# A change to a kernel

A Trainium2 kernel in raw Bass. Each change is traced through the code before it is run; then its result is given, and at the end why.

## The inputs

From the reference program:

~~~python
D_MODEL = 1024
BATCH = 1
SEQ = 256
DEPTH = 2
HEAD_DIM = 64
ROPE_THETA = 10000.0
EPS = 1e-6
SWA_WIDTH = D_MODEL // 2
SWA_Q_HEADS = SWA_WIDTH // HEAD_DIM
SWA_KV_HEADS = SWA_Q_HEADS // 4
SWA_GROUP = SWA_Q_HEADS // SWA_KV_HEADS
WINDOW = 128
BLOCK = 128
DIFF_V_DIM = 2 * HEAD_DIM
DIFF_WIDTH = D_MODEL - SWA_WIDTH
DIFF_HEADS = DIFF_WIDTH // DIFF_V_DIM
MIX_WIDTH = SWA_WIDTH + DIFF_WIDTH
COL_QA = SWA_Q_HEADS * HEAD_DIM
COL_KA = SWA_KV_HEADS * HEAD_DIM
COL_VA = SWA_KV_HEADS * HEAD_DIM
COL_QD = DIFF_HEADS * 2 * HEAD_DIM
COL_KD = DIFF_HEADS * 2 * HEAD_DIM
COL_VD = DIFF_HEADS * DIFF_V_DIM
IN_COLS = COL_QA + COL_KA + COL_VA + COL_QD + COL_KD + COL_VD
SPLITS = [COL_QA, COL_QA + COL_KA, COL_QA + COL_KA + COL_VA,
          COL_QA + COL_KA + COL_VA + COL_QD,
          COL_QA + COL_KA + COL_VA + COL_QD + COL_KD]
D_FF = 3584
N_EXPERTS = 8
TOP_K = 2
MOE_ROWS = 256
N_DENSE = (DEPTH + 1) // 2
N_MOE = DEPTH // 2
N_MOD = 6
def setup_inputs(seed: int = 0) -> dict:
    key = jax.random.key(seed)
    ks = jax.random.split(key, 24)
    f32 = jnp.float32
    nrm = lambda k, shape, s: jax.random.normal(k, shape, f32) * s
    D, F, E = D_MODEL, D_FF, N_EXPERTS
    return {
        "x": nrm(ks[0], (BATCH, SEQ, D), 1.0),
        "c": nrm(ks[1], (BATCH, D), 1.0),
        "positions": jnp.broadcast_to(jnp.arange(SEQ, dtype=jnp.int32)[None, :], (BATCH, SEQ)),
        "ada_w": nrm(ks[2], (DEPTH, D, N_MOD * D), D ** -0.5),
        "ada_b": nrm(ks[3], (DEPTH, N_MOD * D), 0.02),
        "norm_mix_g": 1.0 + nrm(ks[4], (DEPTH, D), 0.02),
        "norm_ffn_g": 1.0 + nrm(ks[5], (DEPTH, D), 0.02),
        "w_in": nrm(ks[6], (DEPTH, D, IN_COLS), D ** -0.5),
        "w_out": nrm(ks[7], (DEPTH, MIX_WIDTH, D), MIX_WIDTH ** -0.5),
        "sink": nrm(ks[8], (DEPTH, SWA_Q_HEADS), 0.5),
        "lam_q1": nrm(ks[9], (DEPTH, HEAD_DIM), 0.1),
        "lam_k1": nrm(ks[10], (DEPTH, HEAD_DIM), 0.1),
        "lam_q2": nrm(ks[11], (DEPTH, HEAD_DIM), 0.1),
        "lam_k2": nrm(ks[12], (DEPTH, HEAD_DIM), 0.1),
        "subln_g": 1.0 + nrm(ks[13], (DEPTH, DIFF_V_DIM), 0.02),
        "ffn_w_gate": nrm(ks[14], (N_DENSE, D, F), D ** -0.5),
        "ffn_w_up": nrm(ks[15], (N_DENSE, D, F), D ** -0.5),
        "ffn_w_down": nrm(ks[16], (N_DENSE, F, D), F ** -0.5),
        "router_w": nrm(ks[17], (N_MOE, D, E), D ** -0.5),
        "moe_w_gate": nrm(ks[18], (N_MOE, E, D, F), D ** -0.5),
        "moe_w_up": nrm(ks[19], (N_MOE, E, D, F), D ** -0.5),
        "moe_w_down": nrm(ks[20], (N_MOE, E, F, D), F ** -0.5),
        "final_g": 1.0 + nrm(ks[21], (D,), 0.02),
    }
def setup_inputs(seed=0):
    import zlib
    import numpy as np
    out = dict(_drawn_inputs(seed))
    spreads = {}
    factors = {'norm_mix_g': 2.72,
     'sink': 64.0,
     'lam_q1': 4.274,
     'lam_q2': 2.974,
     'subln_g': 3.343,
     'final_g': 7.581}
    for name, (base, spread) in spreads.items():
        noise = np.random.default_rng([zlib.crc32(name.encode()), seed]).standard_normal(out[name].shape)
        drawn = base * np.exp(spread * noise) if base else spread * noise
        out[name] = __import__('jax').numpy.asarray(drawn.astype(out[name].dtype))
    for name, factor in factors.items():
        out[name] = (out[name] * factor).astype(out[name].dtype)
    return out
~~~

## The kernel

This version passes the check below. Parts that the changes do not touch are left out, as marked.

~~~python
import math
from contextlib import ExitStack
import numpy as np
import concourse.bass as bass
from concourse import mybir
ALU = mybir.AluOpType
ACT = mybir.ActivationFunctionType
AX_X = mybir.AxisListType.X
F32 = mybir.dt.float32
F32R = mybir.dt.float32r
I32 = mybir.dt.int32
U32 = mybir.dt.uint32
# ... lines 13 to 15 left out
DEPTH = 2
# ... lines 17 to 41 left out
ADA_CHUNKS = 12
RING = 3
ADA_FIRST = 4
ADA_LATER = [[(layer, n) for n in range(ADA_FIRST, ADA_CHUNKS)] for layer in range(DEPTH)]
ADA_STEP = [0, 1, 2, 3, 4, 5, 6, 7]
# ... lines 47 to 51 left out
FF_BASE = [b + OUT_PARTS for b in OUT_BASE]
UNITS = 16
PAIRS = UNITS // 2
IN_ORDER = [(0, 0), (1, 0), (0, 1), (1, 1)] + [(c, t) for c in range(2, IN_CHUNKS) for t in range(NT)]
OUT_ORDER = [(0, 0), (1, 0), (0, 1), (1, 1)]
OUT_BANK = {(0, 0): 2, (1, 0): 4, (0, 1): 3, (1, 1): 5}
# ... lines 58 to 85 left out
def loaded(s, p):
# ... lines 87 to 101 left out
def plan_ring():
    loads, holder, plan = [0] * RING, [None] * RING, {}
    def put(name, slot, holds):
        plan[name] = (slot, holder[slot], loads[slot] + 16)
        loads[slot] += 16
        holder[slot] = holds
    def mixer(layer, at):
# ... lines 109 to 111 left out
        for i, (of, n) in enumerate(ADA_LATER[layer]):
            put(("ada", of, n), (at + IN_CHUNKS + 1 + i) % RING, ("ada", ADA_CHUNKS * of + n + 1))
# ... lines 114 to 118 left out
    for c, dmas in enumerate((2, 2, 1)):
        loads[c] += 16 * dmas * NB
        holder[c] = ("split", FF_BASE[0] + PARTS * (NB - 1) + 2 * c + 2)
    for (of, n), slot in zip(ADA_DENSE, ADA_DENSE_SLOT):
        put(("ada", of, n), slot, ("ada", ADA_CHUNKS * of + n + 1))
# ... lines 124 to 126 left out
def build(nc, x_in, c_in, positions, inv_freq, ada_w, ada_b, mix_g, ffn_g, w_in, w_out, sink,
# ... lines 128 to 130 left out
    with ExitStack() as ctx:
# ... lines 132 to 193 left out
        before = place("before", [P, P], F32)
# ... lines 195 to 267 left out
        ps = ctx.enter_context(nc.psum_tensor("ps", [P, 8, 512], F32))
        def sem(name):
            return ctx.enter_context(nc.semaphore(name))
        w_loaded = [sem(f"w_loaded{i}") for i in range(RING)]
# ... lines 272 to 277 left out
        ada_used, mod_ready, cols_ps, cols_ready = sem("ada_used"), sem("mod_ready"), sem("cols_ps"), sem("cols_ready")
# ... lines 279 to 327 left out
        ] + [(lamv[:, i, :], lam.rearrange("l n -> (l n)").partition_broadcast(P))
             for i, lam in enumerate((lam_q1, lam_k1, lam_q2, lam_k2))]
# ... lines 330 to 380 left out
        def _(sp):
            def free(holder):
# ... lines 383 to 385 left out
                if what == "ada":
                    sp.wait_ge(ada_used, value)
# ... lines 388 to 390 left out
            def load(name, dst, src):
                slot, holder, _ = plan[name]
                free(holder)
                sp.dma_start(dst, src).then_inc(w_loaded[slot], 16)
            def ada(chunks):
                for layer, n in chunks:
                    slot = plan[("ada", layer, n)][0]
                    load(("ada", layer, n), W[:, slot, :].rearrange("p (k n) -> p k n", k=2),
                         ada_v[layer, n // 4, n % 4])
            def columns_in(layer):
                for c in range(IN_CHUNKS):
                    n = 512 if c < IN_CHUNKS - 1 else 256
                    slot = plan[("in", layer, c)][0]
                    load(("in", layer, c), W[:, slot, 0:KD * n].rearrange("p (k n) -> p k n", k=KD),
                         in_v[layer, :, :, 512 * c:512 * c + n])
            def columns_out(layer, c):
                slot = plan[("out", layer, c)][0]
                load(("out", layer, c), W[:, slot, :].rearrange("p (k n) -> p k n", k=KD),
                     out_v[layer, :, :, 512 * c:512 * c + 512])
            def mixer(layer):
                columns_in(layer)
                columns_out(layer, 0)
                ada(ADA_LATER[layer])
                columns_out(layer, 1)
            def dense():
                gate_v, up_v, down_v = dense_v
                with sp.Fori(0, NB) as j:
                    for c in range(2):
# ... lines 419 to 422 left out
                        for g, view in enumerate((gate_v, up_v)):
                            src = view[0, bass.ds(j, 1), :, 4 * c:4 * c + 4, :]
                            sp.dma_start(dst[:, :, g, :], src.rearrange("b p k n -> p (b k) n")).then_inc(
                                w_loaded[c], 16)
# ... lines 427 to 430 left out
                    sp.dma_start(W[:, 2, :].rearrange("p (k n) -> p k n", n=D),
                                 src.rearrange("b p k n -> p (b k) n")).then_inc(w_loaded[2], 16)
            def load_gate_up(e, n, p):
# ... lines 434 to 436 left out
                for g, view in enumerate((moe_gate_v, moe_up_v)):
# ... lines 438 to 449 left out
            def first_free(r):
                if r < 2:
                    sp.wait_ge(ada_used, 2 * ADA_CHUNKS)
# ... lines 453 to 459 left out
            def slot(s, e, before, first=False):
# ... lines 461 to 466 left out
                for n in range(NPH):
# ... lines 468 to 476 left out
                    for d, p in enumerate(DOWN_AT[n]):
# ... lines 478 to 495 left out
            sp.wait_ge(ada_used, ADA_CHUNKS)
# ... lines 497 to 499 left out
            slot(0, 0, None, True)
            with sp.Fori(0, N_EXP - 1) as s:
                slot(s + 1, s + 1, s)
            sp.wait_ge(table_ready, 1)
            with sp.Fori(0, MAX_OVER) as o:
                used = sp.value_load(table[0:1, 1, bass.ds(o, 1)], min_val=0, max_val=1)
                with sp.If(used > 0):
                    prior = sp.value_load(table[0:1, 0, bass.ds(o, 1)], min_val=0, max_val=N_EXP - 1)
                    e = sp.value_load(table[0:1, 0, bass.ds(o + 1, 1)], min_val=0, max_val=N_EXP - 1)
                    slot(o + N_EXP, e, prior)
# ... lines 510 to 518 left out
        def _(pool):
# ... lines 520 to 536 left out
            def norm(n):
                for i, t in enumerate(tiles_of(n)):
# ... lines 539 to 541 left out
            def spread_gate(layer, which):
                r, done = 1 + which, (gate_mix, gate_ff)[which]
                pool.wait_ge(mod_ready, 3 * layer + r + 1)
# ... lines 545 to 576 left out
        def _(act):
# ... lines 578 to 585 left out
            def high(q, wslot, hslot, off, n, loaded, freed):
                act.wait_ge(w_loaded[wslot], loaded)
# ... lines 588 to 608 left out
                    src = turned_rows(n, i)
                else:
                    act.wait_ge(tr_copied, copied(n, i))
                    src = tmp_part(i)
                act.activation(token_part(hTh, i), src, ACT.Copy).then_inc(tr_hi, 1)
            def straight_part(kind, layer, c, h):
                q, wslot, hslot, off, n, freed = list(straight_parts(kind, layer, c))[h]
                high(q, wslot, hslot, off, n, plan[(kind, layer, c)][2], freed)
            def attention(layer):
                for m in range(0, QK_TILES // 2, 2):
                    act.wait_ge(qkT_ps, 7 * layer + m + 1)
                    act.activation(qkT[:, 2 * m:2 * m + 2, :], ps[:, 2, :].rearrange("p (m n) -> p m n", m=2),
                                   ACT.Copy).then_inc(qkT_even, 1)
                for j in range(PAIRS + 2):
                    if j in (5, 9):
                        t = j // 4 - 1
                        act.wait_ge(o_done, PAIRS * layer + 4 * t + 2)
                        for h in range(N_DIFF):
                            at = WIN_WIDTH + h * P
                            act.activation(qk[:, t, h * P:h * P + P], xn[:, t, at:at + P], ACT.Square,
                                           accum_out=ssq_d[:, N_DIFF * t + h:N_DIFF * t + h + 1]).then_inc(dsq_done, 1)
                    if j >= 2:
                        for i in range(2 * j - 4, 2 * j - 2):
                            u, par = UNITS * layer + i, i % 2
                            n = 4 if pair(i) < 4 else 2
                            act.wait_ge(pt_ps, u + 1)
                            if i >= 2:
                                act.wait_ge(o_ps, u - 1)
                            act.activation(PT[:, par, 0:n, :], ps[:, 3, 0:n * P].rearrange("p (k n) -> p k n", k=n),
                                           ACT.Copy).then_inc(pt_done, 1)
                    if j == PAIRS:
                        turned_high(3 * layer + 1, 0)
                        turned_high(3 * layer + 1, 1)
                    if j < PAIRS:
                        u, q, par = PAIRS * layer + j, j % 4, j % 2
                        act.wait_ge(max_done, u + 1)
                        for n in range(4):
                            e = act.activation(E[:, par, n, :], score_rows(par)[:, n, :], ACT.Exp,
                                               bias=negm[:, q, n:n + 1], scale=SCALE, accum_out=sums[:, q, n:n + 1])
                        if pair(2 * j) < 4:
                            e = act.activation(sinke[:, q, :], sinkm[:, q, :], ACT.Exp)
                        e.then_inc(exp_done, 1)
            def high_part(base, loads, b, i):
                per = 32 if i < 4 else 16
                high(None, i // 2, i // 2, (i % 2) * PART, PART,
                     b * per + (loads[i // 2] + per), b * PARTS + (base + i - 5))
            def dense():
                base, nu = FF_BASE[0], 4
                part = lambda b, i: high_part(base, plan["dense"], b, i)
                def silu(b, i):
                    if i < nu - 1:
                        act.wait_ge(gu_ps, b * (nu - 1) + (i + 1))
                    else:
                        act.wait_ge(parts_used, b * PARTS + (base + 4))
                    act.activation(sg[:, i % 2, :], ps[:, 4 + i % 2, 0:HB], ACT.Silu).then_inc(silu_done, 1)
                def turned(b, i, one_bank):
                    act.wait_ge(at_ps, b * nu + (i + 1))
                    act.activation(aTh[:, i % 2, :, :], turn_bank(i, one_bank).rearrange("p (k n) -> p k n", k=2),
                                   ACT.Copy).then_inc(at_hi, 1)
                def first():
                    part(0, 4)
                    silu(0, 0)
                    part(0, 5)
                    turned(0, 0, False)
                    turned_high(2, 2)
                    turned_high(2, 3)
                    silu(0, 1)
                    turned(0, 1, False)
                    silu(0, 2)
                    after(0)
                def after(b):
                    part(b + 1, 0)
# ... lines 681 to 688 stand in the diff
                    part(b, 5)
                    silu(b, 0)
                    for i in range(1, nu - 1):
                        turned(b, i - 1, one_bank)
                        silu(b, i)
                def last():
                    b = NB - 1
                    before_last_units(b, True)
                    square(2, 0)
                    turned(b, nu - 2, True)
                    silu(b, nu - 1)
                    straight_part("in", 1, 0, 0)
                    turned(b, nu - 1, True)
                    turned_high(3, 0)
                    turned_high(3, 1)
                    straight_part("in", 1, 0, 1)
                first()
                act.dma_start(x_rows.rearrange("s p n -> p s n"),
                              fing[:].unsqueeze(1).broadcast_to([P, N_SLOT + 1, D])).then_inc(rows_filled, 16)
                act.dma_start(y_rows[N_EXP - 1:].rearrange("s p n -> p s n"),
                              fing[:].unsqueeze(1).broadcast_to([P, MAX_OVER + 1, D])).then_inc(rows_filled, 16)
                with act.Fori(0, NB - 2) as j:
                    before_last_units(j + 1, False)
                    after(j + 1)
                last()
            def chunk_high(s, p):
                act.wait_ge(m_loaded[RAW_OF[p]], loaded(s, p))
                value = taken_earlier(s, p, HIGH_OF)
                if value is None:
                    act.wait_ge(parts_used, OUT_BASE[1] + (4 if p else 2))
                else:
                    act.wait_ge(m_used, value)
                act.activation(raw_hi[HIGH_OF[p]][:], raw[RAW_OF[p]][:], ACT.Copy).then_inc(m_hi, 1)
            def act_turned(f, wide):
                n = wide // P
                act.wait_ge(m_at_ps, f)
                act.activation(maTh[:, 0:n, :], ps[:, 6:8, :].rearrange("p b (j n) -> p (b j) n", n=P)[:, 0:n, :],
                               ACT.Copy).then_inc(m_at_hi, 1)
            def affine(n, ks):
                if 0 in ks:
                    act.wait_ge(turned_ps, n + (-1))
                for k in ks:
                    a = act.activation(xsT[:, k, P:], ps[:, 6 + k // 4, (k % 4) * P:(k % 4) * P + P], ACT.Identity,
                                       bias=modc[:, 1, 3, k:k + 1], scale=A[:, 1, 1, k:k + 1])
                if KD - 1 in ks:
                    a.then_inc(xs_ready, 1)
            def first_input():
                for half in range(2):
                    act.wait_ge(gather_ps, half + 1)
                    ks = slice(4 * half, 4 * half + 4)
                    for k in range(4 * half, 4 * half + 4):
                        a = act.activation(xsT[:, k, P:], ps[:, 6 + half, (k % 4) * P:(k % 4) * P + P], ACT.Identity,
                                           bias=modc[:, 1, 3, k:k + 1], scale=A[:, 1, 1, k:k + 1])
                    if half:
                        a.then_inc(xs_ready, 1)
                        act.wait_ge(xs_ready, 1)
                    else:
                        a.then_inc(first_hi, 1)
                        act.wait_ge(first_hi, 1)
                    act.activation(hTh[:, ks, 0:P], xsT[:, ks, P:], ACT.Copy).then_inc(slot_hi if half else first_hi, 1)
            def input_high(n):
                act.wait_ge(xs_ready, n)
                act.activation(hTh[:, :, 0:P], xsT[:, :, P:], ACT.Copy).then_inc(slot_hi, 1)
            def slot(s, first=False):
                def silu(n):
                    u = WIDE[n] // HU
                    act.wait_ge(m_used, taken(s, GU_AT[n][-1]))
                    act.activation(m_sg[:, 0:u, :], ps[:, 2:2 + u, 0:HU], ACT.Silu).then_inc(m_silu, 1)
                if not first:
                    chunk_high(s, 0)
                    chunk_high(s, 1)
                    chunk_high(s, 2)
# ... lines 761 to 865 left out
            slot(0, True)
            with act.Fori(0, N_EXP - 1) as s:
                slot(s + 1)
            act.wait_ge(table_ready, 1)
            with act.Fori(0, MAX_OVER) as o:
                used = act.value_load(table[0:1, 1, bass.ds(o, 1)], min_val=0, max_val=1)
                with act.If(used > 0):
                    slot(o + N_EXP)
# ... lines 874 to 878 left out
        def _(dve):
# ... lines 880 to 933 left out
            def mod_round(layer, r):
                dve.wait_ge(ada_used, ADA_CHUNKS * layer + 4 * r + 4)
                dve.wait_ge(bias_loaded, 256 if layer else 128 if r else 64)
                bank = 7 if (layer, r) == (1, 0) else 2
                dve.tensor_tensor(modrow[:, r, :], ps[:, bank, :], modrow[:, r, :], ALU.add).then_inc(mod_ready, 1)
            def mod_columns(n):
                dve.wait_ge(cols_ps, n + 1)
                for layer, r, bank in COLUMN_ROUNDS[n]:
                    i = dve.tensor_copy(modc[:, layer, 2 * r:2 * r + 2, :].rearrange("p a (b i) -> p (a b) i", i=4),
                                        ps[:, bank, :].rearrange("p (i g x) -> p g i x", g=4, x=32)[:, :, :, 0])
# ... lines 944 to 965 left out
            def turned_copy(n, i):
# ... lines 967 to 971 left out
                for kk in range(4):
                    kd = 4 * q + kk
                    a = dve.tensor_scalar(tmp_part(i)[:, kk, :], turned_rows(n, i)[:, kk, :], A[:, layer, f, kd:kd + 1],
# ... lines 975 to 981 left out
            def rope(layer, c, t):
# ... lines 983 to 990 left out
                bank = ps[:, j % 4, :]
                last = None
                for col, heads, tile in ROPE_GROUPS[c]:
                    if last is not None:
                        then(last)
                    src = bank[:, col:col + heads * HEAD].rearrange("p (h a n) -> p h a n", h=heads, a=2)
# ... lines 997 to 1012 left out
                for col, n, to in V_GROUPS[c]:
                    last = dve.tensor_copy(v[:, t, to:to + n], bank[:, col:col + n])
# ... lines 1015 to 1060 left out
                                          rec[:, q, 0:2].unsqueeze(2).broadcast_to([P, 2, P]), ALU.mult)
                i.then_inc(o_done, 1)
            def attention(layer):
                for m in range(1, QK_TILES // 2, 2):
                    dve.wait_ge(qkT_ps, 7 * layer + m + 1)
                    dve.tensor_copy(qkT[:, 2 * m:2 * m + 2, :],
                                    ps[:, 3, :].rearrange("p (m n) -> p m n", m=2)).then_inc(qkT_odd, 1)
                for j in range(PAIRS + 3):
                    if j < PAIRS:
                        maxima(layer, j)
                    if 1 <= j <= PAIRS:
                        probabilities(layer, j - 1)
                    if j >= 3:
                        head_out(layer, j - 3)
                    if j == PAIRS + 1:
                        turned_low(3 * layer + 1, 0)
                        turned_low(3 * layer + 1, 1)
                    if j in (5, 9):
                        t = j // 4 - 1
                        dve.wait_ge(dsq_done, N_DIFF * (NT * layer + t + 1))
                        four = slice(N_DIFF * t, N_DIFF * t + N_DIFF)
                        dve.tensor_scalar(ms_d[:, four], ssq_d[:, four], 1.0 / P, EPS, ALU.mult,
                                          ALU.add).then_inc(dms_done, 1)
                    if j in (6, 10):
                        t = j // 4 - 1
                        dve.wait_ge(drstd_done, NT * layer + t + 1)
                        for h in range(N_DIFF):
                            o = xn[:, t, WIN_WIDTH + h * P:WIN_WIDTH + h * P + P]
                            n = N_DIFF * t + h
                            dve.scalar_tensor_tensor(out=o, in0=o, scalar=rstd_d[:, n:n + 1],
                                                     in1=subgs[:, layer, :], op0=ALU.mult,
                                                     op1=ALU.mult).then_inc(mix_done, 1)
                    for c, (of, n) in enumerate(ADA_LATER[layer]):
                        if n % 4 == 3 and ADA_STEP[c] + 1 == j:
                            mod_round(of, n // 4)
            def mixed(layer, n):
                c, t = OUT_ORDER[n]
                if t == 0:
                    dve.wait_ge(wo_ps, OUT_CHUNKS * layer + c + 1)
                else:
                    dve.wait_ge(parts_used, OUT_BASE[layer] + 2 * c + 2)
                cols = slice(512 * c, 512 * c + 512)
                then(dve.tensor_tensor(tmp_row[:, n % 2, :], ps[:, OUT_BANK[(c, t)], :], gate[:, 0, cols], ALU.mult))
                dve.tensor_tensor(x[:, t, cols], x[:, t, cols], tmp_row[:, n % 2, :], ALU.add).then_inc(x_mixed, 1)
            def low_part(base, b, i):
                low(b * PARTS + (base + i), i // 2, i // 2, (i % 2) * PART, PART)
            def dense():
                base, nu = FF_BASE[0], 4
                part = lambda b, i: low_part(base, b, i)
                def gated(b, i):
                    dve.wait_ge(silu_done, b * nu + (i + 1))
                    dve.tensor_tensor(act_sb[:, i % 2, :], sg[:, i % 2, :], ps[:, 4 + i % 2, HB:2 * HB],
                                      ALU.mult).then_inc(act_done, 1)
                def turned(b, i, one_bank):
                    dve.wait_ge(at_hi, b * nu + (i + 1))
                    dve.tensor_tensor(aTl[:, i % 2, :, :], turn_bank(i, one_bank).rearrange("p (k n) -> p k n", k=2),
                                      aTh[:, i % 2, :, :].bitcast(F32), ALU.subtract).then_inc(at_lo, 1)
                def first():
                    gated(0, 0)
                    part(0, 4)
                    turned_copy(2, 2)
                    turned(0, 0, False)
                    turned_copy(2, 3)
                    turned_low(2, 2)
                    turned_low(2, 3)
                    gated(0, 1)
                    part(0, 5)
                    turned(0, 1, False)
                    gated(0, 2)
                    after(0)
                def after(b):
# ... lines 1132 to 1139 stand in the diff
                    part(b, 4)
                    part(b, 5)
                    gated(b, 0)
                    for i in range(1, nu - 1):
                        turned(b, i - 1, one_bank)
                        gated(b, i)
                def last():
                    b = NB - 1
                    before_last_units(b, True)
                    dense_out(0)
                    mod_round(1, 0)
                    mean_square(2, 0)
                    turned(b, nu - 2, True)
                    normal(2, 0)
                    gated(b, nu - 1)
                    mod_columns(2)
                    turned_copy(3, 0)
                    turned(b, nu - 1, True)
                    turned_copy(3, 1)
                    turned_low(3, 0)
                    low_of("in", 1, 0, 0)
                    turned_low(3, 1)
                    low_of("in", 1, 0, 1)
                first()
                with dve.Fori(0, NB - 2) as j:
                    before_last_units(j + 1, False)
                    after(j + 1)
                last()
            def chunk_low(s, p):
                r, h = RAW_OF[p], HIGH_OF[p]
                dve.wait_ge(m_hi, taken(s, p))
                dve.tensor_tensor(raw_lo[r][:], raw[r][:], raw_hi[h][:].bitcast(F32), ALU.subtract).then_inc(m_lo, 1)
            def act_turned(f, wide):
                n = wide // P
                dve.wait_ge(m_at_hi, f)
                dve.tensor_tensor(maTl[:, 0:n, :], ps[:, 6:8, :].rearrange("p b (j n) -> p (b j) n", n=P)[:, 0:n, :],
                                  maTh[:, 0:n, :].bitcast(F32), ALU.subtract).then_inc(m_at_lo, 1)
            def gated_output(s, used):
                dve.wait_ge(m_used, used)
                dve.wait_ge(y_stored, s * 16 + 16)
                dve.tensor_tensor(ysb[:].rearrange("p (h n) -> p h n", h=2), ps[:, 0:2, :],
                                  gate[:, 1, :].rearrange("p (h n) -> p h n", h=2), ALU.mult).then_inc(y_ready, 1)
            def slot(s, first=False):
                def gated(n):
                    u = WIDE[n] // HU
                    dve.wait_ge(m_silu, s * NPH + (n + 1))
                    dve.tensor_tensor(m_act[:].rearrange("p (u n) -> p u n", n=HU)[:, 0:u, :], m_sg[:, 0:u, :],
                                      ps[:, 2:2 + u, HU:2 * HU], ALU.mult).then_inc(m_act_done, 1)
                if not first:
                    chunk_low(s, 0)
                    chunk_low(s, 1)
                    chunk_low(s, 2)
                    act_turned(s * NPH, WIDE[3])
                chunk_low(s, 3)
                if first:
                    rows_of_tokens()
                else:
                    chunk_low(s, 4)
                chunk_low(s, 5)
                gated(0)
                chunk_low(s, 6)
                chunk_low(s, 7)
                act_turned(s * NPH + 1, WIDE[0])
                if not first:
                    gated_output(s + (-1), taken(s, SKIPPED))
                for p in (8, 9, 10):
                    chunk_low(s, p)
                gated(1)
                for p in (11, 12, 13):
                    chunk_low(s, p)
                act_turned(s * NPH + 2, WIDE[1])
# ... lines 1211 to 1406 left out
            dve.tensor_tensor(rwl[:], rw[:], rwh[:].bitcast(F32), ALU.subtract).then_inc(rw_lo, 1)
            normal(1, 0)
            mixed(0, 2)
            mod_columns(1)
            low_part(FF_BASE[0], 0, 2)
            turned_copy(2, 0)
            turned_copy(2, 1)
            turned_low(2, 0)
            turned_low(2, 1)
            mixed(0, 3)
            low_part(FF_BASE[0], 0, 3)
            mean_square(1, 1)
            normal(1, 1)
            dense()
            dense_out(1)
            low_of("in", 1, 1, 0)
            mean_square(2, 1)
            normal(2, 1)
            low_of("in", 1, 1, 1)
            turned_copy(3, 2)
            turned_copy(3, 3)
            turned_low(3, 2)
            turned_low(3, 3)
            projected(1)
            attention(1)
            straight("out", 1, 1)
            dve.wait_ge(gate_mix, 8 * 16 * DEPTH)
            mixed(1, 0)
            turned_low(4, 2)
            turned_low(4, 3)
            mixed(1, 1)
            mean_square(3, 0)
            normal(3, 0)
            mixed(1, 2)
            mod_columns(3)
            turned_copy(5, 0)
            turned_copy(5, 1)
            turned_low(5, 0)
            turned_low(5, 1)
            mixed(1, 3)
            logits(0)
            mean_square(3, 1)
            chosen_of(0)
            normal(3, 1)
            turned_copy(5, 2)
            turned_copy(5, 3)
            turned_low(5, 2)
            turned_low(5, 3)
            logits(1)
            chosen_of(1)
            places()
            chunk_low(0, 0)
            dve.memset(done_mark[:], 0.0).then_inc(y_stored, 16)
            dve.wait_ge(gate_ff, 8 * 16 * DEPTH)
            first_input(0)
            chunk_low(0, 1)
            first_input(1)
            chunk_low(0, 2)
            slot(0, True)
            expert_table()
            shares()
            split_weights()
            with dve.Fori(0, N_EXP - 1) as s:
                slot(s + 1)
            dve.wait_ge(table_ready, 1)
            with dve.Fori(0, MAX_OVER) as o:
                used = dve.value_load(table[0:1, 1, bass.ds(o, 1)], min_val=0, max_val=1)
                with dve.If(used > 0):
                    slot(o + N_EXP)
            extra = dve.value_load(table[0:1, 1, MAX_OVER:MAX_OVER + 1], min_val=0, max_val=MAX_OVER)
            last_down(extra + N_EXP)
            dve.wait_ge(late_loaded, 32)
# ... lines 1479 to 1497 stand in the diff
                    for i in range(4):
                        mm = pe.transpose(ps[:, bank, i * P:i * P + P], modrow[:, r, i * P:i * P + P], ident[:])
                mm.then_inc(cols_ps, 1)
            def turn_rows_of(n, i):
                t, q = i // 2, i % 2
                pe.wait_ge(xn_done, {0: 0, 2: 2, 3: 4, 5: 6}[n] + t + 1) if n % 3 != 1 else None
                for kk in range(4):
                    at = (4 * q + kk) * P
                    mm = pe.transpose(turned_rows(n, i)[:, kk, :], xn[:, t, at:at + P], ident[:])
                mm.then_inc(tr_ps, 1)
            def wait_part(q):
                pe.wait_ge(hi_done, q + 1)
                pe.wait_ge(lo_done, q + 1)
            def three(dst, stat_hi, stat_lo, hi, lo, start, stop):
                pe.matmul(dst, stat_hi, hi, start=start, stop=False, skip_group_check=True)
                pe.matmul(dst, stat_hi, lo, start=False, stop=False, skip_group_check=True)
                return pe.matmul(dst, stat_lo, hi, start=False, stop=stop, skip_group_check=True)
            def project(kind, layer, c, t, ks=range(KD)):
                n = 3 * layer + (1 if kind == "out" else 0)
                parts = list(straight_parts(kind, layer, c))
                hslot, width = parts[0][2], parts[0][4] // 4
                hi, lo = (h[:, 0:KD * width].rearrange("p (k n) -> p k n", k=KD) for h in halves(hslot))
                bank = OUT_BANK[(c, t)] if kind == "out" else IN_ORDER.index((c, t)) % 4
                if kind == "in":
                    j = IN_ORDER.index((c, t))
                    if j >= 4 and 0 in ks:
                        pe.wait_ge(rope_done, 2 * IN_CHUNKS * layer + j - 3)
                tok = slice(t * P, t * P + P)
                for k in ks:
                    if t == 0 and k % 4 == 0:
                        wait_part(parts[k // 4][0])
                    if c == 0 and k % 4 == 0:
                        pe.wait_ge(tr_lo, TURNS * n + 2 * t + k // 4 + 1)
                    mm = three(ps[:, bank, 0:width], hTh[:, k, tok], hTl[:, k, tok], hi[:, k, :], lo[:, k, :],
                               k == 0, k == KD - 1)
                    if t and k % 4 == 3:
                        mm.then_inc(parts_used, 1)
                if t == 0 and KD - 1 in ks:
                    mm.then_inc(proj_ps if kind == "in" else wo_ps, 1)
            def attention(layer):
                pe.wait_ge(rope_done, 2 * IN_CHUNKS * (layer + 1))
                for m in range(QK_TILES // 2):
                    if m >= 2:
                        s, per = (qkT_even, 4) if m % 2 == 0 else (qkT_odd, 3)
                        pe.wait_ge(s, per * layer + m // 2)
                    for h in range(2):
                        for t in range(NT):
                            mm = pe.transpose(ps[:, 2 + m % 2, h * SEQ + t * P:h * SEQ + t * P + P],
                                              qk[:, t, (2 * m + h) * P:(2 * m + h) * P + P], ident[:])
                    mm.then_inc(qkT_ps, 1)
                pe.wait_ge(qkT_even, 4 * layer + 4)
                pe.wait_ge(qkT_odd, 3 * layer + 3)
                def scores_of(j):
                    u, par, t = PAIRS * layer + j, j % 2, j // 4
                    if j >= 2:
                        pe.wait_ge(exp_done, u - 1)
                    for e in range(2):
                        m = pair(2 * j + e)
                        for h in range(2):
                            if m < 4:
                                q_tile, k_tile = m, 4 + (m // 2 + h) % 2
                            else:
                                q_tile, k_tile = 2 + m, 6 + m
                            rows = slice(HEAD * h, HEAD * h + HEAD)
                            mm = pe.matmul(ps[:, 4 + 2 * par + h, e * SEQ:e * SEQ + SEQ],
                                           qkT[rows, q_tile, t * P:t * P + P], qkT[rows, k_tile, :],
                                           start=True, stop=True)
                    mm.then_inc(s_ps, 1)
                def turn_probs(i):
                    u, j = UNITS * layer + i, i // 2
                    pe.wait_ge(probs_done, PAIRS * layer + j + 1)
                    if i:
                        pe.wait_ge(pt_done, u)
                    for n in range(4 if pair(i) < 4 else 2):
                        mm = pe.transpose(ps[:, 3, n * P:n * P + P],
                                          E[:, j % 2, 2 * (n // 2) + i % 2, (n % 2) * P:(n % 2) * P + P], ident[:])
                    mm.then_inc(pt_ps, 1)
                def values(i):
                    u, j, m = UNITS * layer + i, i // 2, pair(i)
                    pe.wait_ge(pt_done, u + 1)
                    if j >= 2:
                        pe.wait_ge(o_done, PAIRS * layer + j - 1)
                    for h in range(2 if m < 4 else 1):
                        width = HEAD if m < 4 else P
                        col = (m // 2) * HEAD if m < 4 else P + (m - 4) * P
                        to = (i % 2) * P + h * width
                        for kt in range(NT):
                            mm = pe.matmul(ps[:, j % 2, to:to + width], PT[:, i % 2, 2 * h + kt, :],
                                           v[:, kt, col:col + width], start=(kt == 0), stop=(kt == NT - 1))
                    mm.then_inc(o_ps, 1)
                for j in range(PAIRS + 3):
                    if j < PAIRS:
                        scores_of(j)
# ... lines 1591 to 1604 stand in the diff
                        turn_rows_of(3 * layer + 1, 0)
                        turn_rows_of(3 * layer + 1, 1)
            def gate_up(i, ks, b, is_first):
                half, t = i % 2, i // 2
                tok = slice(t * P, t * P + P)
                cols = slice(half * HB, half * HB + HB)
                for k in ks:
                    if i == 0 and k % 2 == 0:
                        wait_part(b * PARTS + (FF_BASE[0] + k // 2))
                    if is_first and half == 0 and k % 4 == 0:
                        pe.wait_ge(tr_lo, TURNS * 2 + 2 * t + k // 4 + 1)
                    mm = three(ps[:, 4 + i % 2, :].rearrange("p (g n) -> p g n", g=2), hTh[:, k, tok], hTl[:, k, tok],
                               hg_ff[0][:, k // 4, k % 4, :, cols], hg_ff[1][:, k // 4, k % 4, :, cols],
                               k == 0, k == KD - 1)
                    if i == 3 and k % 2 == 1:
                        mm.then_inc(parts_used, 1)
                    elif i < 3 and k == KD - 1:
                        mm.then_inc(gu_ps, 1)
            def turn(i, b, one_bank):
                pe.wait_ge(act_done, b * 4 + (i + 1))
                if one_bank:
                    pe.wait_ge(at_lo, b * 4 + i)
                for n in range(2):
                    mm = pe.transpose(turn_bank(i, one_bank)[:, n * P:n * P + P], act_sb[:, i % 2, n * P:n * P + P],
                                      ident[:])
                mm.then_inc(at_ps, 1)
            def down(i, ns, b, is_first, is_last=False):
                half, t = i % 2, i // 2
                if 0 in ns:
                    pe.wait_ge(at_hi, b * 4 + (i + 1))
                    pe.wait_ge(at_lo, b * 4 + (i + 1))
                    if t == 0:
                        wait_part(b * PARTS + (FF_BASE[0] + 4 + half))
                for n in ns:
                    k = 2 * half + n
                    for h in range(2):
                        cols = slice(512 * h, 512 * h + 512)
                        mm = three(ps[:, 2 * t + h, :], aTh[:, i % 2, n, :], aTl[:, i % 2, n, :],
                                   hd_ff[0][:, k, cols], hd_ff[1][:, k, cols], is_first and k == 0, False)
                if 1 in ns and t:
                    mm.then_inc(parts_used, 1)
                elif is_last and i == 1:
                    mm.then_inc(tile_ps, 1)
            def dense():
                low_k, high_k = range(0, KD // 2), range(KD // 2, KD)
                def first():
                    gate_up(0, range(KD), 0, True)
                    pe.wait_ge(x_mixed, 4)
                    gate_up(1, low_k, 0, True)
                    turn(0, 0, False)
                    turn_rows_of(2, 2)
                    turn_rows_of(2, 3)
                    gate_up(1, high_k, 0, True)
                    down(0, (0, 1), 0, True)
                    after(0, True)
                def one(b):
                    gate_up(0, range(KD), b, False)
                    gate_up(1, low_k, b, False)
                    turn(0, b, False)
                    gate_up(1, high_k, b, False)
                    down(0, (0, 1), b, False)
                    after(b, False)
                def after(b, is_first):
                    gate_up(2, low_k, b, is_first)
                    turn(1, b, False)
                    gate_up(2, high_k, b, is_first)
                    down(1, (0, 1), b, is_first)
                    gate_up(3, low_k, b, is_first)
                    turn(2, b, False)
                    gate_up(3, high_k, b, is_first)
                    down(2, (0,), b, is_first)
                    turn(3, b, False)
                    down(2, (1,), b, is_first)
                    down(3, (0, 1), b, is_first)
                def last():
                    b = NB - 1
                    gate_up(0, range(KD), b, False)
                    ada_chunk(*ADA_DENSE[0], 7)
# ... lines 1683 to 1685 left out
                    ada_chunk(*ADA_DENSE[1], 7)
# ... lines 1687 to 1690 left out
                    ada_chunk(*ADA_DENSE[2], 7)
                    down(1, (0, 1), b, False, True)
                    ada_chunk(*ADA_DENSE[3], 7)
# ... lines 1694 to 1707 left out
            def logits(t):
                pe.wait_ge(rw_lo, 1)
                tok = slice(t * P, t * P + P)
                for k in range(KD):
                    if k % 4 == 0:
                        pe.wait_ge(tr_lo, TURNS * 5 + 2 * t + k // 4 + 1)
                    for i, (w, a) in enumerate(((rwh, hTh), (rwl, hTh), (rwh, hTl), (rwl, hTl))):
# ... lines 1715 to 1739 left out
            def expert_gate_up(s, n, p):
# ... lines 1741 to 1743 left out
                for u in range(WIDE[n] // HU):
                    cols = slice(u * HU, u * HU + HU)
                    for kk in range(per):
                        k = per * GU_AT[n].index(p) + kk
                        mm = three(ps[:, 2 + u, :].rearrange("p (g n) -> p g n", g=2), hTh[:, k, 0:P],
                                   hTl[:, k, 0:P], hi[:, kk, :, cols], lo[:, kk, :, cols], k == 0, k == KD - 1)
# ... lines 1750 to 1772 left out
            def slot(s, first=False):
                if not first:
                    pe.wait_ge(slot_lo, s + 1)
                for n in range(NPH):
# ... lines 1777 to 1786 left out
                    if not begins:
# ... lines 1788 to 1791 left out
                        for d, p in enumerate(DOWN_AT[n]):
# ... lines 1793 to 1826 left out
            for n in range(ADA_FIRST):
                ada_chunk(0, n)
# ... lines 1829 to 1835 left out
            def mixed(layer):
                n = 3 * layer
                attention(layer)
                pe.wait_ge(mod_ready, 3 * layer + 3)
# ... lines 1840 to 1869 left out
            slot(0, True)
            with pe.Fori(0, N_EXP - 1) as s:
                slot(s + 1)
            pe.wait_ge(table_ready, 1)
            with pe.Fori(0, MAX_OVER) as o:
                used = pe.value_load(table[0:1, 1, bass.ds(o, 1)], min_val=0, max_val=1)
                with pe.If(used > 0):
                    slot(o + N_EXP)
# ... lines 1878 to 1897 left out
~~~

## The check

Each version is built for the chip and then run in the instruction-level simulator with its race detector on. The run must end, and the outputs must be finite and agree with the reference within bounds. A version can fail by a data race, a semaphore race, a deadlock, NaN or inf, wrong values, a read of memory that it has not written, or a refusal by the build. The simulator fills memory that was never written with NaN and refuses most reads of bytes that still belong to an earlier tile. The race detector takes semaphore waits and drains, with what follows from them, as order. Queue order serves between TensorE's matmuls and transposes, except in the row-tile case below; on another engine it does not order a compute instruction's write after an earlier compute instruction's read, whatever the distance. It also counts as data races, when nothing orders them, two engines on one PSUM bank and 32-partition quadrant, reads included; two matmuls from different row tiles of one tiling mode into one bank and quadrant; and two Pool instructions in which different Q7 cores both read or both write the same 16 partitions, the cores being counted from each operand's start partition. A wait on an engine's compute instruction covers its earlier compute instructions. Most reads of SBUF or PSUM bytes last written under another tensor's name are refused, padding included.

## Change 1, to the kernel above

~~~diff
--- before.py
+++ after.py
@@ -681,8 +681,8 @@
                     turned(b, nu - 2, False)
                     part(b + 1, 1)
                     silu(b, nu - 1)
+                    turned(b, nu - 1, False)
                     part(b + 1, 2)
-                    turned(b, nu - 1, False)
                     part(b + 1, 3)
                 def before_last_units(b, one_bank):
                     part(b, 4)
@@ -1132,8 +1132,8 @@
                     turned(b, nu - 2, False)
                     part(b + 1, 0)
                     gated(b, nu - 1)
+                    turned(b, nu - 1, False)
                     part(b + 1, 1)
-                    turned(b, nu - 1, False)
                     part(b + 1, 2)
                     part(b + 1, 3)
                 def before_last_units(b, one_bank):
@@ -1479,19 +1479,21 @@
             last_slot()
         @block.tensor
         def _(pe):
-            def ada_chunk(layer, n, bank=2):
+            def ada_chunk(layer, n, bank=2, kks=(0, 1)):
                 slot, _, loaded = plan[("ada", layer, n)]
                 r, q = n // 4, n % 4
-                pe.wait_ge(w_loaded[slot], loaded)
-                if q == 0 and layer + r:
-                    pe.wait_ge(mod_ready, 3 * layer + r)
-                for kk in range(2):
+                if 0 in kks:
+                    pe.wait_ge(w_loaded[slot], loaded)
+                    if q == 0 and layer + r:
+                        pe.wait_ge(mod_ready, 3 * layer + r)
+                for kk in kks:
                     k = 2 * q + kk
                     for g in range(4):
                         mm = pe.matmul(ps[32 * g:32 * g + 32, bank, :], c_rep[:, k, :],
                                        W[:, slot, kk * 2048 + g * 512:kk * 2048 + g * 512 + 512],
                                        start=(k == 0), stop=(k == KD - 1))
-                mm.then_inc(ada_used, 1)
+                if 1 in kks:
+                    mm.then_inc(ada_used, 1)
             def mod_columns(n):
                 pe.wait_ge(mod_ready, (1, 3, 4, 6)[n])
                 for _, r, bank in COLUMN_ROUNDS[n]:
@@ -1591,14 +1593,18 @@
                     a = 2 * (j - 2)
                     if 0 <= a < UNITS:
                         turn_probs(a)
+                    for c, (of, n) in enumerate(ADA_LATER[layer]):
+                        if ADA_STEP[c] == j:
+                            ada_chunk(of, n, kks=(0,))
                     if a >= 2:
                         values(a - 1)
                     if 0 <= a < UNITS:
                         turn_probs(a + 1)
-                        values(a)
                     for c, (of, n) in enumerate(ADA_LATER[layer]):
                         if ADA_STEP[c] == j:
-                            ada_chunk(of, n)
+                            ada_chunk(of, n, kks=(1,))
+                    if 0 <= a < UNITS:
+                        values(a)
                     if j == PAIRS - 1:
                         pe.wait_ge(mix_done, N_DIFF * (NT * layer + 1))
                         pe.wait_ge(exp_done, PAIRS * layer + PAIRS - 1)
~~~

### Trace

**Step 1. The hunks.**
- Hunk 1 (ACT, dense `after`): `turned(b, nu - 1, False)` moves ahead of `part(b + 1, 2)`. Touches `at_ps`, `at_hi`, `aTh[:, 1]`, `turn_bank(3)`, `w_loaded`, `hi_done`, the `freed` wait.
- Hunk 2 (DVE, dense `after`): `turned(b, nu - 1, False)` moves ahead of `part(b + 1, 1)`. Touches `at_hi`, `at_lo`, `aTl[:, 1]`, `lo_done`.
- Hunk 3 (PE `ada_chunk`): new argument `kks`. Waits go with kk=0, `ada_used` goes with kk=1. Bank 2, `W[:, slot]`.
- Hunk 4 (PE attention loop): each chunk is split. The kk=0 half follows `turn_probs(a)`, the kk=1 half follows `turn_probs(a + 1)`, and `values(a)` now comes after it.

**Step 2. Hunk 1, deadlock?** ACT order is now silu(b,3), turned(b,3), part(b+1,2), part(b+1,3). `turned(b,3)` waits `at_ps >= 4b+4`: 4 for b=0, 8 for b=1. PE gives it in `turn(3, b)`, which needs `act_done >= 4b+4`, from DVE `gated(b,3)`, from ACT `silu(b,3)`, which is issued earlier. PE instructions ahead of `turn(3)` include `gate_up(3)` and `down(2,(0,))`. Their `wait_part` calls name parts of block b only. `part(b+1,2)` is first needed by `gate_up(0, b+1)`, after `down(3,b)`. No cycle forms.

**Step 3. Hunk 1, write of `aTh[:, 1]`.** The previous reader is `down(1,b)` on PE. The wait on `at_ps` names the transpose of `turn(3,b)`, which follows `down(1,b)` on PE, and a wait on an engine's compute instruction covers its earlier compute instructions. DVE also read `aTh[:, 1]` in `turned(b,1)`. PE `down(1)` waited `at_lo >= 4b+2`, so that read is covered too. The read of `turn_bank(3)` follows the same wait.

**Step 4. Hunk 1, the moved part.** `part(b+1,2)` now runs later and keeps its own waits. Its `freed` value is `(b+1)*PARTS + base + 2 - 5`, unchanged. Parts still go out in order 0,1,2,3, so `hi_done` counts the same events. The code after the swapped pair has both waits behind it, as before. The only loss is that `turned(b,3)` no longer inherits the waits of part 2, and step 3 shows its own wait suffices.

**Step 5. Hunk 2.** DVE `turned(b,3)` waits `at_hi >= 4b+4`, given by ACT `turned(b,3)`. ACT instructions ahead of it are part(b+1,0), turned(b,2), part(b+1,1) and silu(b,3). Could ACT part(b+1,1) need DVE part(b+1,1), now later? The printed arguments are `loaded` and `freed`. `freed` is numbered like `parts_used`, which PE increments in `gate_up(3,b)`. The body of `high` is left out. A high half does not depend on its own low half. The load of block b+1 into slot 0 depends on consumption of block b; those SP waits are left out. The write of `aTl[:, 1]` follows `down(1,b)` through at_hi → at_ps. The PSUM read follows ACT's read through `at_hi`. Its neighbour `gated(b,3)` reads bank 5 and writes `act_sb`, which `turned` does not touch.

**Step 6. Hunk 3.** The default `kks=(0,1)` reproduces the old body for `ADA_FIRST` and `ADA_DENSE`. With a split, `ada_used` rises once per chunk, on the last kk=1 matmul. MATMULs complete in program order (the Trainium skill, PSUM — Partial Sum Buffer), so the slot is released only after all eight matmuls. k=0 keeps `start`, k=7 keeps `stop`. Counts 5…12 for layer 0 are unchanged.

**Step 7. Hunk 4, PE order by hand (PAIRS=8).**
- j=0: scores(0), ada n=4 half 0 (waits `w_loaded`, `mod_ready >= 1`), half 1.
- j=2: scores(2), turn_probs(0), ada n=6 half 0, turn_probs(1), half 1, values(0).
- j=3: scores(3), turn_probs(2), n=7 half 0, values(1), turn_probs(3), half 1 (`ada_used`=8), values(2).
- j=4: scores(4), turn_probs(4), n=8 half 0 (q=0, r=2, waits `mod_ready >= 2`), values(3), turn_probs(5), half 1, values(4).
- j=7: n=11, `ada_used`=12. From j=8 to 10 no chunk runs.

**Step 8. Does an interleaved matmul break the bank 2 group?** Between the halves, transposes write bank 3 and `values` writes bank j%2, so 0 or 1. Scores use banks 4–7. A start clears bits only in the bank of its output (the Trainium skill, PSUM — Partial Sum Buffer). The group of a round already spanned four steps of j with these same instructions in between. The sums are intact.

**Step 9. The `mod_ready >= 2` wait moved earlier: cycle?** At j=4 it now precedes values(3), turn_probs(5) and values(4). DVE runs `mod_round(0,1)` at the end of its j=4 (c=3, `ADA_STEP`+1=4). The DVE prerequisites:
- `maxima(4)` needs scores(4), already issued.
- `probabilities(3)` needs `exp_done` for pair 3. ACT j=3 first copies PT for i=2,3, needing `pt_ps` 3 and 4 and `o_ps` 1 and 2, that is values(0) and values(1). All of these fall in PE j≤3.
- `head_out(1)` handles pair 1, units 2 and 3. Both write `ps[:, 1]` in values(2) and values(3). `values` waits `o_done >= j-1` per pair, and `o_done` counts PAIRS per layer, so one `head_out` covers a whole pair.

So `head_out(1)` reads the output of values(3) and has to wait `o_ps >= 4`. The wait line is left out. The printed counts, with one `i.then_inc(o_done, 1)` per pair and values(3) writing columns 128–255 of bank 1, force that dependence in code that passes the race check.

**Step 10. Following it.** In the old order PE j=4 ran turn_probs(4), values(3), turn_probs(5), values(4), then the wait on `mod_ready`. `o_ps` reached 4 before that wait. In the new order PE stops at `pe.wait_ge(mod_ready, 2)` before values(3), with `o_ps` at 3. DVE j=4 stops in `head_out(1)` for `o_ps >= 4`, ahead of `mod_round(0,1)` in the same iteration. `mod_ready` stands at 1, from round 0. The only printed increment of `mod_ready` is in `mod_round`, on DVE. PE waits on DVE and DVE waits on PE.

**Step 11. Cross-check of the index.** c=4 gives n=8, q=0, r=2, `layer + r` is true, value `3*0+2`=2. `mod_round(0,1)` follows `ada_used >= 8` and raises `mod_ready` from 1 to 2. This agrees with `mixed` waiting 3 after three rounds. The cycle depends on no timing.

**Step 12. Anything earlier?** In j=0–3 the half 0 at j=0 writes bank 2 after the `qkT_even` wait, as before. values(a) moving later adds no wait, and ACT's `o_ps >= u-1` waits are still met. Hunks 1 and 2 act only in the dense block, after layer 0 attention, and are never reached.

**Step 13. Forecast.** Hunks 1 to 3 close. Hunk 4 places the `mod_ready` wait ahead of values(3), which DVE needs before it can reach `mod_round`. The run should hang at j=4 of layer 0 attention on every schedule. The remaining doubt is the unprinted wait in `head_out`.

Verdict before the run: it deadlocks (chance of passing: 4 in 100).

### Result

The version deadlocked.

~~~text
DeadlockException: Deadlock detected!
simulate(): machine quiescent with 30 timeline(s) still parked — deadlock:
  Core 0: DVE waits for PE, PE waits for DVE.
  The program has branches, so an instruction said to be still to come may never run.
  Core 0: DVE is stuck at I-2401 (TensorTensor, kernel.py:1060): o_ps (Sem147) is 3 and must be >= 4. PE I-4064 (Matmult, kernel.py:1587) would add 1, but comes 5 instructions after I-4058, where PE is stuck; 28 more instructions would add to it.
  Core 0: PE is stuck at I-4058 (Matmult, kernel.py:1492): mod_ready (Sem122) is 1 and must be >= 2. DVE I-2404 (TensorTensor, kernel.py:938) would add 1, but comes 2 instructions after I-2401, where DVE is stuck; 4 more instructions would add to it.
  Core 0: SP i
~~~

## Trying a fix

Steps 9 to 11 found this: PE I-4058 (line 1492) holds `mod_ready` at 1, needing 2, ahead of `values(3)`; DVE I-2401 (line 1060) holds `o_ps` at 3, needing 4, ahead of `mod_round`. Chunks opening a round need their first half after `values(a - 1)`. The message is cut at SP.

~~~diff
--- before.py
+++ after.py
@@ -1595,8 +1595,11 @@
                         turn_probs(a)
                     for c, (of, n) in enumerate(ADA_LATER[layer]):
-                        if ADA_STEP[c] == j:
+                        if ADA_STEP[c] == j and n % 4:
                             ada_chunk(of, n, kks=(0,))
                     if a >= 2:
                         values(a - 1)
+                    for c, (of, n) in enumerate(ADA_LATER[layer]):
+                        if ADA_STEP[c] == j and n % 4 == 0:
+                            ada_chunk(of, n, kks=(0,))
                     if 0 <= a < UNITS:
                         turn_probs(a + 1)
~~~

At j=4 `values(3)` now raises `o_ps` to 4 before PE waits for `mod_ready`, so `head_out(1)` and `mod_round` can finish without `turn_probs(5)`. Layer 1 has the same order with values 4 and 5. Chunks keep their order, the wait still guards bank 2, and `ada_used` is unchanged. The remaining risk is a left-out wait in `maxima` or `probabilities`, or a race in the dense reordering, which the deadlock hid; both look unlikely. Chance of passing: 88 in 100.

The patched version passed the check.

The pass confirms the new place of the `mod_ready` wait and the reordered `turned` calls, together and not hunk by hunk; the patched version was not run on a chip. The patch cures the fault. It gives up the first half ahead of `values(a - 1)` for n=8 alone: the cause's "Chunks opening a round" is too wide, since n=4 runs at j=0, where `if a >= 2:` is false. No other printed place needs mending.

## Why change 1 failed

The rule comes from the code: a wait holds back everything that follows it on its engine, so no increment that the other side needs first may stand behind it.

Before the change the whole `ada_chunk` followed `values(3)` and `values(4)`, which kept the same wait harmless.

A chip would hang too (not run), since the cycle depends on no timing. The Trainium skill, Debugging Trainium Hangs, names unsatisfiable semaphore waits as a cause of hangs.

The trace in hindsight. Steps 9 and 10 decided it, and step 11 checked the index. One detail of step 2 is false: `gate_up(3)` and `down(2,(0,))` issue no `wait_part` at all, since the call needs `i == 0` in `gate_up` and `t == 0` in `down`. Its conclusion that no cycle forms stands.

Step 9 inferred the left-out wait in `head_out` from the printed counts, and the message confirms its value, which settles the doubt of step 13. Step 5 rested on the left-out body of `high` and on left-out SP waits. The patched version keeps the reordered `turned` calls and the split `ada_chunk`, so its pass agrees with the conclusions of steps 2 to 6 and 8 in the simulator, without testing any of them alone.

To carry over. When a routine that opens with a semaphore wait is split or moved earlier in an engine's stream, list the increments it now precedes. Then check whether the engine that satisfies the wait needs any of them first, directly or through another engine.
